# A change to a kernel

A Trainium2 kernel in Tile for eight cores. Each change is traced through the code before it is run; then its result is given, and at the end why.

## The inputs

From the reference program:

~~~python
D_MODEL = 1024
BATCH = 1
SEQ = 128
DEPTH = 2
DEC_BATCH = 1
DEC_SEQ = 1024
PAST_LEN = 256
GRID_W = 64
N_EVEN = (DEPTH + 1) // 2
N_ODD = DEPTH // 2
A_WIDTH = D_MODEL // 2
HEAD_DIM = 64
N_HEADS_A = A_WIDTH // HEAD_DIM
WIN_H_MAX = 8
WIN_W = 16
B_WIDTH = D_MODEL - A_WIDTH
POOL_WINDOWS = (2, 4, 8, 16)
N_POOL = len(POOL_WINDOWS)
POOL_GROUP = B_WIDTH // N_POOL
C_WIDTH = D_MODEL
CONV_K = 31
D_FF = 2816
FFN_CONV_K = 3
N_MOD = 6
Q_BLOCK = 128
EPS = 1e-6
NEG_INF = -1e30
kernel_name = "hybrid_natten_pool_conformer_dit_step"
_drawn_inputs = setup_float32
def setup_float32(seed: int = 0) -> dict:
    key = jax.random.key(0)
    ks = jax.random.split(key, 32)
    f32 = jnp.float32
    def nrm(k, shape, s):
        return jax.random.normal(k, shape, f32) * s
    def gain(k, shape):
        return 1.0 + 0.02 * jax.random.normal(k, shape, f32)
    D = D_MODEL
    return {
        "x_prompt": nrm(ks[0], (BATCH, SEQ, D), 1.0),
        "x_sample": nrm(ks[1], (DEC_BATCH, DEC_SEQ, D), 1.0),
        "cache_k": nrm(ks[2], (DEC_BATCH, N_EVEN, PAST_LEN, N_HEADS_A, HEAD_DIM), 1.0),
        "cache_v": nrm(ks[3], (DEC_BATCH, N_EVEN, PAST_LEN, N_HEADS_A, HEAD_DIM), 1.0),
        "c": nrm(ks[4], (DEC_BATCH, D), 1.0),
        "c_ctx": nrm(ks[5], (D,), 1.0),
        "norm_mix": gain(ks[6], (DEPTH, D)),
        "norm_ffn": gain(ks[7], (DEPTH, D)),
        "w_mod": nrm(ks[8], (DEPTH, D, N_MOD * D), 0.5 * D ** -0.5),
        "b_mod": nrm(ks[9], (DEPTH, N_MOD * D), 0.02),
        "w_in_ab": nrm(ks[10], (N_EVEN, D, 3 * A_WIDTH + B_WIDTH), D ** -0.5),
        "q_gain": gain(ks[11], (N_EVEN, HEAD_DIM)),
        "k_gain": gain(ks[12], (N_EVEN, HEAD_DIM)),
        "rpb": nrm(ks[13], (N_EVEN, N_HEADS_A, 2 * WIN_H_MAX - 1, 2 * WIN_W - 1), 0.1),
        "pool_w": nrm(ks[14], (N_EVEN, N_POOL, POOL_GROUP, POOL_GROUP), POOL_GROUP ** -0.5),
        "pool_scale": gain(ks[15], (N_EVEN, B_WIDTH)),
        "w_out_ab": nrm(ks[16], (N_EVEN, A_WIDTH + B_WIDTH, D), (A_WIDTH + B_WIDTH) ** -0.5),
        "conv_pw1": nrm(ks[17], (N_ODD, D, 2 * C_WIDTH), D ** -0.5),
        "conv_dw": nrm(ks[18], (N_ODD, CONV_K, C_WIDTH), CONV_K ** -0.5),
        "conv_dw_b": nrm(ks[19], (N_ODD, C_WIDTH), 0.02),
        "conv_ln_g": gain(ks[20], (N_ODD, C_WIDTH)),
        "conv_ln_b": nrm(ks[21], (N_ODD, C_WIDTH), 0.02),
        "conv_pw2": nrm(ks[22], (N_ODD, C_WIDTH, D), C_WIDTH ** -0.5),
        "ffn_w_in": nrm(ks[23], (DEPTH, D, 2 * D_FF), D ** -0.5),
        "ffn_conv_w": nrm(ks[24], (DEPTH, FFN_CONV_K, 2 * D_FF), FFN_CONV_K ** -0.5),
        "ffn_conv_b": nrm(ks[25], (DEPTH, 2 * D_FF), 0.02),
        "ffn_w_out": nrm(ks[26], (DEPTH, D_FF, D), D_FF ** -0.5),
    }
def setup_float32(seed=0):
    import zlib
    import numpy as np
    out = dict(_drawn_inputs(seed))
    spreads = {}
    factors = {'cache_k': 16.342,
     'cache_v': 14.204,
     'norm_mix': 2.806,
     'norm_ffn': 6.423,
     'q_gain': 8.0,
     'k_gain': 9.862,
     'rpb': 64.0,
     'pool_scale': 8.0,
     'conv_dw_b': 24.15,
     'conv_ln_g': 200.0,
     'conv_ln_b': 191.179,
     'ffn_conv_b': 7.008}
    for name, (base, spread) in spreads.items():
        noise = np.random.default_rng([zlib.crc32(name.encode()), seed]).standard_normal(out[name].shape)
        drawn = base * np.exp(spread * noise) if base else spread * noise
        out[name] = __import__('jax').numpy.asarray(drawn.astype(out[name].dtype))
    for name, factor in factors.items():
        out[name] = (out[name] * factor).astype(out[name].dtype)
    return out
def setup_inputs():
    return {k: jnp.asarray(v).astype(jnp.bfloat16) for k, v in setup_float32(0).items()}
~~~

## The kernel

This version passes the check below. Parts that the changes do not touch are left out, as marked.

~~~python
import contextlib
import ml_dtypes
import numpy as np
from concourse import bass, mybir
from concourse.expressions import smax, smin
BF = mybir.dt.bfloat16
F32 = mybir.dt.float32
A = mybir.AluOpType
AF = mybir.ActivationFunctionType
ET = mybir.EngineType
G = [list(range(8))]
EPS = 1e-6
NEG = -1e30
W = 148
WI = 146
# ... lines 16 to 31 left out
def band_tables():
    tab = np.zeros((4, 128, 6, 128), np.float32)
    def window(n, w):
        m = np.zeros((n, n), np.float64)
        for t in range(n):
            lo = min(max(t - w // 2, 0), n - 1)
            hi = min(max(t - w // 2 + w - 1, 0), n - 1)
# ... lines 39 to 79 left out
def kernel(tc, ins, outs):
# ... lines 81 to 93 left out
    def dep(inst, name, sync=True):
        cls = mybir.DependencyClass.Sync if sync else mybir.DependencyClass.NoSync
        tc.add_manual_dep(inst, name, mybir.DependencyInfo(cls, mybir.DependencyReason.DATA), reason="order")
    with contextlib.ExitStack() as es:
        P1 = es.enter_context(tc.sbuf_pool(name="persist", bufs=1))
        RING = es.enter_context(tc.sbuf_pool(name="ring", bufs=21))
        WK = es.enter_context(tc.sbuf_pool(name="work", bufs=3))
        psum = {}
        def psum_phase(name, **bufs):
# ... lines 103 to 105 left out
            pool = psum["es"].enter_context(tc.psum_pool(name=name, bufs=8, reuse_waits="tile"))
            psum["pool"] = pool
            psum["bufs"] = bufs
        def mm(shape, dt=F32, tag="mm"):
            return psum["pool"].tile(shape, dt, tag=tag, name=tag, bufs=psum["bufs"][tag])
        def P(shape, dt, name, tag=None):
            return P1.tile(shape, dt, name=name, tag=tag or name)
# ... lines 113 to 117 left out
        gates = []
# ... lines 119 to 133 left out
        def kchunk(src2d, c0, k0=0, nk=8):
            def f(t):
                cols = slice(c0, c0 + 256) if isinstance(c0, int) else bass.ds(c0, 256)
                v = src2d[k0 * 128 : (k0 + nk) * 128, cols].rearrange("(k p) n -> p k n", p=128)
                yield t[:, 0:nk, :], v
            return wload(f)
        def mchunk(l, c0, parts=1):
# ... lines 141 to 146 left out
        def rowset(name, n):
            t = P([n, 128], BF, "row_" + name)
            state = [0]
            def add(eng, key, ap2d):
# ... lines 151 to 163 left out
        one = P([128, 1], F32, "one")
# ... lines 165 to 189 left out
        ident = cb[:, 0:128]
# ... lines 191 to 233 left out
        def warm(n, cols=512):
            p = mm([128, 512], tag="mm" if "mm" in psum["bufs"] else "op")
            for _ in range(n):
                nc.tensor.matmul(p[:, 0:cols], ones128, ones[:, 0:cols], start=True, stop=True)
        warm(8)
        pars = {}
        def transpose_rows(name, t):
            n = t.shape[0]
            p = mm([128, n], BF, tag="mm" if "mm" in psum["bufs"] else "tp")
            nc.tensor.transpose(p[:], t[:], ident[0:n, 0:n])
# ... lines 244 to 246 left out
        def pcol(key, i=0, n=1):
            name, r = rows[key]
            return pars[name][:, r + i : r + i + n]
        sc = P([128, 2], BF, "sc")
        ce = P([128, 2], F32, "ce")
        snd1 = P([128, 8, 2, WI], BF, "snd1", tag="snd1")
# ... lines 253 to 257 left out
        nc.vector.tensor_scalar(out=ce[:], in0=cc_[:], scalar1=-1.0, scalar2=40.0, op0=A.mult, op1=A.min)
        nc.scalar.activation(ce[:], ce[:], AF.Exp)
        nc.scalar.activation(ce[:], ce[:], AF.Ln, bias=one[:])
        nc.scalar.activation(ce[:], ce[:], AF.Exp, scale=-1.0)
# ... lines 262 to 264 left out
        nc.vector.tensor_tensor(out=sc[:], in0=ce[:], in1=cc_[:], op=A.mult)
        def modmm(ps, i0, t, n=16):
# ... lines 267 to 274 left out
        def modsum(dst, every, bias, between=lambda: None):
            n = dst.shape[1]
            nc.vector.tensor_reduce(
                out=dst.rearrange("p j t -> p (j t)"),
                in_=every[:].rearrange("p r j t -> p (j t) r"),
                axis=mybir.AxisListType.X,
                op=A.add,
            )
            between()
            nc.vector.tensor_tensor(out=dst, in0=dst, in1=bias.unsqueeze(2).broadcast_to([128, n, 2]), op=A.add)
        def coll(dst, src, **kw):
            with tc.collective(replica_groups=G, shared_outs=[dst], sems=1) as cc:
                inc = cc.remote_dma_broadcast_einops(dst, src, remote_sem=cc.sems[0], **kw)
                cc.wait_inc(cc.sems[0], inc, acquire=[dst])
        def gather(dst, src, pat):
            coll(dst[:], src[:], repeat=pat)
        def a2a(dst, src):
            coll(dst[:], src[:], rearrange="R p S f -> S p R f")
        mod = [P([128, 48, 2], F32, "mod0"), P([128, 48, 2], F32, "mod1")]
        def winc(part):
            return [kchunk(ins["w_in_ab"][0], part * 512 + c * 256) for c in range(2)]
        psm = mm([128, 16, 2])
# ... lines 297 to 301 left out
        gather(every0, mine0, "R p j t -> S p R j t")
        x0 = P([128, 8, W], F32, "x0", tag="xa")
        xps = [mm([128, 2, W]) for _ in range(4)]
# ... lines 305 to 314 left out
        sqs = [WK.tile([128, 2, W], BF, tag="sq2", name="sq2", bufs=4) for _ in range(4)]
        for squares, copies in (((0, 1), ()), ((), (2, 3)), ((2, 3), ()), ((), (0, 1))):
            for k2 in squares:
                nc.scalar.activation(sqs[k2][:], xps[k2][:], AF.Square, scale=1.0 / 32)
# ... lines 319 to 321 left out
        ssn = mm([128, W])
        for i in range(8):
            nc.tensor.matmul(ssn[:], ones128, sqs[i // 2][:, i % 2, :], start=(i == 0), stop=(i == 7))
        def rsq(dst, src, e=eps):
            n = src.shape[-1]
            t = WK.tile([128, 296], F32, tag="lnv", name="lnv", bufs=2)
            tv = t[:, 0:n]
            nc.scalar.activation(tv, src, AF.Ln, bias=e[:])
            return nc.scalar.activation(dst, tv, AF.Exp, scale=-0.5)
# ... lines 331 to 333 left out
        xr = P([128, 8, W], F32, "xr0", tag="xA")
        def xnorm(k2, eng):
            eng.tensor_tensor(
                out=xr[:, 2 * k2 : 2 * k2 + 2, :],
                in0=x0[:, 2 * k2 : 2 * k2 + 2, :],
                in1=rs0[:].unsqueeze(1).broadcast_to([128, 2, W]),
                op=A.mult,
# ... lines 341 to 347 stand in the diff
        modsum(mod[0][:, 0:16, :], every0, pcol("b_mod0", 0, 16), lambda: xnorm(1, nc.vector))
        xnorm(2, nc.vector)
        def mod_scale(l, chunk, gname, name):
            t = P([128, 8, 2], F32, name)
            g = pcol(gname, 8 * l, 8).unsqueeze(2).broadcast_to([128, 8, 2])
            nc.vector.scalar_tensor_tensor(
                out=t[:], in0=mod[l][:, 8 * chunk : 8 * chunk + 8, :], scalar=1.0, in1=g, op0=A.add, op1=A.mult
# ... lines 355 to 362 left out
        cx = slice(130, 147)
        h0f = P([128, 8, 17], F32, "h0f")
        nc.vector.tensor_tensor(out=h0f[:], in0=xr[:, :, cx], in1=ctx_bc(A0, 0), op=A.mult)
        nc.vector.tensor_tensor(out=h0[:, :, cx], in0=h0f[:], in1=ctx_bc(mod[0], 0), op=A.add)
        hc_w = nc.gpsimd.tensor_tensor(out=hf[:, :, cx], in0=h0f[:], in1=ctx_bc(mod[0], 0), op=A.add)
        for t, src in (
# ... lines 369 to 371 left out
        ):
            dep(nc.gpsimd.dma_start(out=t[:], in_=src).ins, hc_w.ins.name)
        sx = slice(1, 130)
        for k in range(8):
            a_, b_ = A0[:, k, 0:1], mod[0][:, k, 0:1]
            if k % 2:
                nc.scalar.activation(h0[:, k, sx], xr[:, k, sx], AF.Identity, bias=b_, scale=a_)
            else:
                nc.vector.tensor_scalar(out=h0[:, k, sx], in0=xr[:, k, sx], scalar1=a_, scalar2=b_, op0=A.mult, op1=A.add)
        for k in range(8):
            a_, b_ = A0[:, k, 0:1], mod[0][:, k, 0:1]
            if k in (1, 4, 7):
                nc.scalar.activation(hf[:, k, sx], xr[:, k, sx], AF.Identity, bias=b_, scale=a_)
            else:
                e = nc.gpsimd if k in (2, 5) else nc.vector
                e.tensor_scalar(out=hf[:, k, sx], in0=xr[:, k, sx], scalar1=a_, scalar2=b_, op0=A.mult, op1=A.add)
            nc.vector.tensor_tensor(out=h0l[:, k, 1:147], in0=hf[:, k, 1:147], in1=h0[:, k, 1:147], op=A.subtract)
        rcv1 = P([128, 8, 2, WI], BF, "rcv1", tag="rcv1")
        sndv = P([128, 8, WI], BF, "sndv")
        rcvv = P([128, 8, WI], BF, "rcvv")
        rcv2 = P([128, 8, W], BF, "rcv2", tag="rcv2")
        kvall = P([128, 8, 128], BF, "kvall")
        everyb = P([128, 8, 32, 2], F32, "everyb", tag="Bf")
        qg = P([128, 1], F32, "qg")
        kg = P([128, 1], F32, "kg")
        def proj(chunks, hs, mids=None):
            ps = [mm([128, 2, WI]) for _ in range(2)]
# ... lines 399 to 414 left out
        def head_sq(ps):
            sq = WK.tile([128, 2, WI], BF, tag="qsq", name="qsq", bufs=4)
            nc.scalar.activation(sq[:], ps[:], AF.Square)
            return sq
        def head_scale(sq):
            s2 = mm([128, 2 * WI])
            nc.tensor.matmul(s2[:], blk, sq[:].rearrange("p j w -> p (j w)"), start=True, stop=True)
            rr = WK.tile([128, 2, WI], F32, tag="qr", name="qr", bufs=3)
# ... lines 423 to 425 left out
        def slots(t, pair, e, a):
            v = t[:, 4 * pair : 4 * pair + 4].rearrange("p (t e) a w -> p t e a w", e=2)
            return v[:, :, e, a, :]
        def vslots(pair, e):
            return sndv[:, 4 * pair : 4 * pair + 4, :].rearrange("p (t e) w -> p t e w", e=2)[:, :, e, :]
        def k_out(pair, ps, rr):
            for e in range(2):
                o = 64 * e
                w = nc.vector.scalar_tensor_tensor(
                    out=slots(snd1, pair, e, 1)[0:64],
# ... lines 436 to 438 left out
                    op0=A.mult,
                    op1=A.mult,
                )
            return w
        qf = [WK.tile([128, 2, WI], F32, tag="qf", name="qf", bufs=2) for _ in range(2)]
        def q_scale(pair, ps, rr):
            nc.vector.scalar_tensor_tensor(out=qf[pair][:], in0=ps[:], scalar=qg[:], in1=rr[:], op0=A.mult, op1=A.mult)
        def q_hi(pair, copy):
            for e in range(2):
                o = 64 * e
                copy[e](slots(snd1, pair, e, 0)[o : o + 64], qf[pair][o : o + 64])
        def q_lo(pair):
            for e in range(2):
                o, u = 64 * e, 64 - 64 * e
                w = nc.vector.tensor_tensor(
                    out=slots(snd1, pair, e, 0)[u : u + 64],
                    in0=qf[pair][o : o + 64],
                    in1=slots(snd1, pair, e, 0)[o : o + 64],
                    op=A.subtract,
                )
            return w
        def one(w, hs, mids=None):
            ps = mm([128, 2, WI])
# ... lines 462 to 482 left out
        nc.vector.tensor_scalar(out=qg[:], in0=pcol("q_gain"), scalar1=1.0, scalar2=None, op0=A.mult)
        nc.vector.tensor_scalar(out=kg[:], in0=pcol("k_gain"), scalar1=8.0, scalar2=None, op0=A.mult)
        def k_fin():
            krr = [head_scale(q) for q in ksq]
            for pair in range(2):
# ... lines 488 to 494 stand in the diff
        q1 = one(winq[1], (h0, h0l), {5: [lambda: q_fin(0, q0, q0sq)]})
        q1sq = head_sq(q1)
        snd_w = []
        def bias_tables():
            for j0, n in ((0, 8), (8, 7)):
                pm = mm([128, 8, 64])
                nc.tensor.matmul(pm[:, 0:n, :], flip, mraw[:, j0 : j0 + n, :], start=True, stop=False)
                nc.tensor.matmul(
                    pm[:, 0:n, :], ident, vneg_t.unsqueeze(1).broadcast_to([128, n, 64]), start=False, stop=True
                )
                for e in range(2):
                    h0_, h1_ = 64 * e, 64 * e + 64
                    copy = nc.scalar.copy if e else nc.vector.tensor_copy
                    copy(mbig[h0_:h1_, j0 + e : j0 + e + n, :], pm[h0_:h1_, 0:n, :])
            nc.gpsimd.tensor_copy(mint[0:64, 0:8, :], mbig[0:64, 3:11, :])
            nc.gpsimd.tensor_copy(mint[64:128, 1:9, :], mbig[64:128, 4:12, :])
            p = mm([128, 2, 128], BF)
            for t in range(2):
                nc.tensor.transpose(p[:, t, :], kc_raw[:, t].rearrange("p e d -> p (e d)"), ident)
            nc.scalar.copy(kch[:], p[:])
        cB = es.enter_context(contextlib.ExitStack())
        cc = cB.enter_context(
            tc.collective(
                replica_groups=G, shared_outs=[rcv1[:], rcvv[:], everyb[:], kvall[:], rcv2[:]], sems=4
            )
        )
        vps = proj(winv, (h0,), {2: [lambda: snd_w.append(q_fin(1, q1, q1sq))]})
        inc = cc.remote_dma_broadcast_einops(
            rcv1[:].rearrange("p r a f -> p r (a f)"),
            snd1[:].rearrange("p r a f -> p r (a f)"),
            remote_sem=cc.sems[0],
            rearrange="R p S f -> S p R f",
# ... lines 527 to 533 stand in the diff
                copy = nc.scalar.copy if e else nc.vector.tensor_copy
                copy(vslots(pair, e)[64:128], ps[64 * e : 64 * e + 64])
        pps = proj(winp, (h0,))
        pts = []
        for pair, ps in enumerate(pps):
# ... lines 539 to 544 stand in the diff
                nc.tensor.matmul(p2[:, j, :], poolw[:, 2 * pair + j, :], pt[:, j, :], start=True, stop=True)
            for j in range(2):
                t = 2 * pair + j
                for e in range(2):
                    o = 64 * e
                    dst, src, sc_ = vslots(pair, e)[0:64, j, :], p2[o : o + 64, j, :], pcol("pool_scale", t)[o : o + 64]
                    if pair:
# ... lines 552 to 562 stand in the diff
        woutc = []
        def woutchunk(c0):
            def f(t):
                v = ins["w_out_ab"][0, :, c0 : c0 + 256].rearrange("(w k p) n -> w p k n", w=2, p=64)
                yield t[0:64, :, :], v[0]
                yield t[64:128, :, :], v[1]
            return wload(f)
        for c in range(4):
            woutc.append(woutchunk(c * 256))
        for r0, r1 in ((0, 4), (4, 8)):
            nc.vector.tensor_copy(rcv1[64:128, r0:r1, 1, :], rcv1[0:64, r0:r1, 1, :])
        kk = rcv1[:, :, 1, :]
        qc = P([128, 8, 16], BF, "qc")
        kc = P([64, 8, 16], BF, "kc")
        vp = P([128, 8, 16], BF, "vp")
        nc.gpsimd.tensor_copy(qc[:], rcv1[:, :, 0, 130:146])
        nc.gpsimd.tensor_copy(kc[:], rcv1[0:64, :, 1, 130:146])
        nc.gpsimd.tensor_copy(vp[:], rcvv[:, :, 130:146])
        snd2 = P([128, 8, W], BF, "snd2", tag="snd2")
        for c0, c1 in ((0, 1), (129, 131), (147, 148)):
            nc.vector.memset(snd2[:, :, c0:c1], 0.0)
        vt = P([128, 9, 192], BF, "vt", tag="gt")
        nc.gpsimd.memset(vt[:, :, 128:192], 1.0)
        def blk_info(c):
            if c == 8:
                return None, 0, 0, 0, 128
            s0 = min(max(2 * c - 4, 0), 8) // 2
            interior = 2 <= c <= 5
            nk = 576 if interior else 512
            j0 = 0 if interior else 2 * s0 - 2 * c + 7
            return interior, s0, nk, j0, nk + 256
        def scores(c):
            interior, s0, nk, jb, tot = blk_info(c)
            sp = mm([128, 1024], tag="big")
# ... lines 597 to 602 left out
            q = rcv1[:, c, 0, 0:128]
            nc.tensor.matmul(sp[:, 0:512], ident, btab[:, jb : jb + 8, :], start=True, stop=False)
            nc.tensor.matmul(sp[:, 0:512], q, kk[:, s0 : s0 + 4, 0:128], start=False, stop=True)
            if interior:
                nc.tensor.matmul(sp[:, 512:576], ident, btab[:, 8, :], start=True, stop=False)
                nc.tensor.matmul(sp[:, 512:576], q, kk[:, s0 + 4, 0:64], start=False, stop=True)
            nc.tensor.matmul(sp[:, nk:tot], q, kch[:].rearrange("p t n -> p (t n)"), start=True, stop=True)
            return sp
        def rowmax(c, sp):
            nmx = WK.tile([128, 1], F32, tag="nmx", name="nmx")
            nc.vector.tensor_reduce(
                out=nmx[:], in_=sp[:, 0 : blk_info(c)[4]], axis=mybir.AxisListType.X, op=A.max, negate=True
            )
            return nmx
        def expo(c, sp, nmx):
            tot = blk_info(c)[4]
            pe = WK.tile([128, 832], BF, tag="pe", name="pe")
            nc.scalar.activation(pe[:, 0:tot], sp[:, 0:tot], AF.Exp, bias=nmx[:])
            return pe
        def pieces(c):
            interior, s0, nk, jb, tot = blk_info(c)
            if c == 8:
                return [(0, 128, vt[:, 8, 64:192])]
            out = [(i * 128, 128, vt[:, s0 + i, 64:192]) for i in range(4)]
            out += [(nk + 128 * t, 128, vcr[:, t, :]) for t in range(2)]
            if interior:
                out.append((512, 64, vt[0:64, s0 + 4, 64:192]))
            return out
        def transposes(c, pe):
            pc = pieces(c)
            n = len(pc)
            tp = mm([128, 7, 128], BF, "tp")
            for i, (o, m, _) in enumerate(pc):
                nc.tensor.transpose(tp[:, i, :], pe[:, o : o + 128], ident)
            return tp, n
        def spread(a, copy):
            tp, n = a
            pT = WK.tile([128, 7, 128], BF, tag="pT", name="pT", bufs=3)
            copy(pT[:, 0:n, :], tp[:, 0:n, :])
            return pT
        def weighted(c, pT, op):
            pc = pieces(c)
            for i, (o, m, v) in enumerate(pc):
                nc.tensor.matmul(op, v, pT[0:m, i, :], start=(i == 0), stop=(i == len(pc) - 1))
        def finish(op, dst):
            k = op.shape[1]
            ln = WK.tile([128, 2, 128], F32, tag="dln", name="dln", bufs=2)
            nc.scalar.activation(ln[64:128, 0:k], op[64:128], AF.Ln)
            den = WK.tile([64, 2, 128], F32, tag="den", name="den", bufs=2)
            nc.scalar.activation(den[:, 0:k], ln[64:128, 0:k], AF.Exp, scale=-1.0)
            o, r = op[0:64], den[:, 0:k]
            if dst.shape[-1] == 16:
                o = o.rearrange("p k (r c) -> p (k r) c", c=16)
                r = r.rearrange("p k (r c) -> p (k r) c", c=16)
            return nc.vector.tensor_tensor(out=dst, in0=o, in1=r, op=A.mult)
        def pooled(b0, b1, p):
            for b in range(b0, b1):
                if b == 8:
                    terms = [(8, 5)]
                elif b == 0:
                    terms = [(0, 3), (1, 2)]
                elif b == 7:
# ... lines 665 to 667 left out
                for i, (sb, bt) in enumerate(terms):
                    nc.tensor.matmul(
                        p[:, b - b0, :], vt[:, sb, 0:64], band[:, bt, :], start=(i == 0), stop=(i == len(terms) - 1)
                    )
        def values(c0, c1, copy):
            p = mm([128, 4, 128], BF, "tp")
            for b in range(c0, c1):
                src = rcvv[:, b, 0:128] if b < 8 else vp[:].rearrange("p r c -> p (r c)")
                nc.tensor.transpose(p[:, b - c0, :], src, ident)
            copy(vt[:, c0:c1, 0:128], p[:, 0 : c1 - c0, :])
        kvo = P([128, 128], BF, "kvo")
        sp, nm, pe_, pT, op = {}, {}, {}, {}, {}
        warm(2)
# ... lines 681 to 685 left out
        psb = mm([128, 32, 2], tag="op")
        modmm(psb, 0, wmb[0])
        for i in range(9):
# ... lines 689 to 691 left out
            tp = transposes(i, pe_[i])
            if i + 1 < 9:
                pe_[i + 1] = expo(i + 1, sp[i + 1], nm[i + 1])
            pT[i] = spread(tp, nc.scalar.copy if i in (1, 4, 7) else nc.vector.tensor_copy)
            if i == 0:
                values(0, 4, nc.vector.tensor_copy)
            if i == 1:
                values(4, 8, nc.scalar.copy)
            if i == 1:
# ... lines 701 to 719 stand in the diff
            for c in (i - 1,) if i < 8 else (7, 8):
                if c < 0:
                    continue
                if c % 2 == 0:
                    op[c // 2] = mm([128, 2, 128], tag="op")
# ... lines 725 to 727 left out
                if c == 8:
                    finish(op[4][:, 0:1, :], snd2[0:64, :, 131:147])
                elif c % 2:
                    finish(op[c // 2][:], snd2[0:64, c - 1 : c + 1, 1:129])
                if i == 8 and c == 7:
# ... lines 733 to 738 stand in the diff
            w = [
                nc.vector.tensor_copy(t[:, 1:8, 130:131], t[:, 0:7, 146:147]),
                nc.vector.tensor_copy(t[:, 0:7, 147:148], t[:, 1:8, 131:132]),
                nc.vector.tensor_copy(t[:, 0:7, 129:130], t[:, 1:8, 1:2]),
# ... lines 743 to 758 stand in the diff
        transpose_rows("c", rowc)
        fcw = []
        for l in range(2):
            ft = P([128, 176], F32, f"fcw{l}")
            p0 = mm([128, 176], BF)
            nc.tensor.transpose(p0[:, 0:128], fct[l][0][:], ident)
            nc.tensor.transpose(p0[:, 128:176], fct[l][1][:], ident[0:48, 0:48])
            nc.scalar.copy(ft[:], p0[:])
            fcw.append(ft)
        warm(4)
        modsum(mod[0][:, 16:48, :], everyb, pcol("b_mod0", 16, 32))
        A0f = mod_scale(0, 4, "norm_ffn", "A0f")
        class Norm:
            def __init__(self, Asc, l, bchunk, lo, hi, masked, name):
                self.A, self.lo, self.hi, self.n = Asc, lo, hi, hi - lo
                self.l, self.bc, self.masked, self.name = l, bchunk, masked, name
                self.Bf = P([128, 8, W], F32, "Bf_" + name, tag="Bf")
                for ty, s0, s1 in SEGS:
                    s0, s1 = max(s0, lo), min(s1, hi)
                    nc.gpsimd.tensor_copy(
                        self.Bf[:, :, s0:s1],
                        mod[l][:, 8 * bchunk : 8 * bchunk + 8, ty : ty + 1].broadcast_to([128, 8, s1 - s0]),
                    )
                if masked:
                    for i, c in enumerate(EDGES):
                        nc.gpsimd.tensor_scalar(
# ... lines 785 to 788 left out
                            op0=A.mult,
                        )
                self.xA = P([128, 8, W], F32, "xA_" + name, tag="xA")
                self.ss = None
                self.sq = []
            def feed(self, x, k):
                lo, hi, n = self.lo, self.hi, self.n
                if self.ss is None:
                    self.ss = mm([128, W])
                    if self.masked:
                        nc.tensor.matmul(self.ss[:, 0:n], ones[0:1, 0:128], emask[0:1, lo:hi], start=True, stop=False)
                sq = WK.tile([128, W], BF, tag="sqn", name="sqn", bufs=4)
# ... lines 801 to 819 stand in the diff
                    k, sq = self.sq.pop(0)
                    nc.tensor.matmul(
                        self.ss[:, 0 : self.n], ones128, sq[:, 0 : self.n],
                        start=(k == 0 and not self.masked), stop=(k == 7),
                    )
            def finish(self):
                lo, hi, n = self.lo, self.hi, self.n
# ... lines 827 to 830 left out
                for k0, k1 in ((0, 1), (1, 2), (6, 8), (2, 4), (4, 6)):
                    e = nc.gpsimd if k0 == 6 else nc.vector
                    sl = slice(k0, k1)
                    e.tensor_tensor(
                        out=self.xA[:, sl, lo:hi],
                        in0=self.xA[:, sl, lo:hi],
                        in1=rs[:, 0:n].unsqueeze(1).broadcast_to([128, k1 - k0, n]),
                        op=A.mult,
                    )
                    w = e.tensor_tensor(
                        out=h[:, sl, lo:hi], in0=self.xA[:, sl, lo:hi], in1=self.Bf[:, sl, lo:hi], op=A.add
                    )
                    if k0 == 6:
                        self.pool_w = w
                warm(6)
                return h
        def residual(dst, x, ps, m, l, chunk, plo, phi):
            for ty, s0, s1 in SEGS:
                s0, s1 = max(s0, plo), min(s1, phi)
                w = nc.vector.scalar_tensor_tensor(
                    out=dst[:, m, s0:s1],
                    in0=ps[:, s0 - plo : s1 - plo],
                    scalar=mod[l][:, 8 * chunk + m, ty : ty + 1],
                    in1=x[:, m, s0:s1],
                    op0=A.mult,
                    op1=A.add,
                )
            return w
        def group_mm(tiles, h, lo, hi, outer):
            ps = [mm([128, hi - lo]) for _ in tiles]
# ... lines 861 to 863 left out
            for k, i in order:
                w, c = tiles[i]
                nc.tensor.matmul(ps[i][:], w[:, k, c : c + 128], h[:, k, lo:hi], start=(k == 0), stop=(k == 7))
            return ps
        n_f0 = Norm(A0f, 0, 3, 0, W, True, "f0")
        x1 = P([128, 8, W], F32, "x1", tag="xb")
        for m in range(8):
            (ps,) = group_mm([(woutc[m // 2], (m % 2) * 128)], rcv2, 0, W, False)
            x1_w = residual(x1, x0, ps, m, 0, 2, 0, W)
            n_f0.feed(x1, m)
            n_f0.stat(2)
        def ffn(l, h, name, after, pre=()):
            pre = list(pre)
            fw = fcw[l]
            table(SILU, after)
            gt = P([128, 22, WI], BF, "gt_" + name, tag="gt")
            def gate_tile(mt, pa, pg):
# ... lines 881 to 887 stand in the diff
                    nc.vector.scalar_tensor_tensor(
                        out=t[:], in0=ps[:, 0:146], scalar=fw[:, ch : ch + 1], in1=t[:], op0=A.mult, op1=A.add
                    )
                    nc.vector.scalar_tensor_tensor(
# ... lines 892 to 898 stand in the diff
                return i
            for j in range(11):
                wa = pre.pop(0) if pre else kchunk(ins["ffn_w_in"][l], j * 256)
                wg = pre.pop(0) if pre else kchunk(ins["ffn_w_in"][l], 2816 + j * 256)
                if j == 0:
# ... lines 904 to 911 left out
            for mc in range(4):
                ws = [kchunk(ins["ffn_w_out"][l], mc * 256, kb, min(8, 22 - kb)) for kb in (0, 8, 16)]
                for sub in range(2):
                    ps = mm([128, WI])
# ... lines 916 to 918 left out
                            ws[k // 8][:, k % 8, sub * 128 : sub * 128 + 128],
                            gt[:, k, :],
                            start=(k == 0),
                            stop=(k == 21),
                        )
# ... lines 924 to 935 stand in the diff
        )
        cc.wait_inc(cc.sems[0], inc, acquire=[every1[:]])
        modsum(mod[1][:], every1, pcol("b_mod1", 0, 48))
        A1m = mod_scale(1, 1, "norm_mix", "A1m")
        A1f = mod_scale(1, 4, "norm_ffn", "A1f")
        n_m1 = Norm(A1m, 1, 0, 1, 147, False, "m1")
        wp = P([128, 4, 8], F32, "wp")
        wp_w = nc.gpsimd.memset(wp[:], 0.0)
        dep(wp_w.ins, n_f0.pool_w.ins.name)
# ... lines 945 to 953 stand in the diff
            out=dg[:],
            in0=i4.unsqueeze(1).broadcast_to([128, 32, 32]),
# ... lines 956 to 963 stand in the diff
        for m, ps in ffn(0, h, "f0", n_f0.last, pre0):
            x2_w = residual(x2, x1, ps, m, 0, 5, 1, 147)
            n_m1.feed(x2, m)
            n_m1.stat(1)
            if m == 2:
                for i in range(2):
                    w = nc.sync.dma_start(out=outs[2 + i][0, 0], in_=kvall[:, :, 64 * i : 64 * i + 64])
                    dep(w.ins, x2_w.ins.name)
        for i, c in enumerate((1, 128, 131, 146)):
            nc.vector.tensor_copy(snd3[:, :, 146 + i : 147 + i], x2[:, :, c : c + 1])
        wa1, wg1 = [], []
        for c in range(4):
            wa1.append(kchunk(ins["conv_pw1"][0], c * 256))
            wg1.append(kchunk(ins["conv_pw1"][0], 1024 + c * 256))
        h1 = n_m1.finish()
        table(SILU, n_m1.last)
        def glu(m, pa, pg):
            th = WK.tile([128, WI], F32, tag="th", name="th", bufs=2)
            t = nc.scalar.activation(th[:], pg[:], AF.Tanh, scale=0.5)
            return t, nc.vector.scalar_tensor_tensor(
                out=snd3[:, m, 0:146], in0=th[:], scalar=1.0, in1=pa[:], op0=A.add, op1=A.mult
            )
        ps = group_mm([(wa1[0], 0), (wg1[0], 0), (wa1[0], 128), (wg1[0], 128)], h1, 1, 147, True)
        glu(0, ps[0], ps[1])
        glu(1, ps[2], ps[3])
        for m in range(2, 8):
            o = (m % 2) * 128
            ps = group_mm([(wa1[m // 2], o), (wg1[m // 2], o)], h1, 1, 147, False)
            t_w, g_w = glu(m, ps[0], ps[1])
        table(LNEXP, t_w)
# ... lines 994 to 1019 stand in the diff
                (CB, 128, snd4[:, :, 131:147]),
            )[part]
            ps = mm([128, n])
            for i in range(8):
                for g in range(4):
                    nc.tensor.matmul(
                        ps[32 * g : 32 * g + 32, :],
                        dg[:, 8 * g + i, :],
                        Bg[:, g, t0 + 4 * i : t0 + 4 * i + n],
                        start=(i == 0),
# ... lines 1030 to 1043 stand in the diff
        halos(snd4)
        inc = cc.remote_dma_broadcast_einops(rcv4[:], snd4[:], remote_sem=cc.sems[2], rearrange="R p S f -> S p R f")
        cc.wait_inc(cc.sems[2], inc, acquire=[rcv4[:]])
        cC.close()
        warm(12)
        n_f1 = Norm(A1f, 1, 3, 0, W, True, "f1")
        for i, c in enumerate(EDGES):
            nc.gpsimd.tensor_copy(x2[:, :, c : c + 1], rcv4[:, :, 148 + i : 149 + i])
        mu = mm([128, W])
        for k in range(8):
            nc.tensor.matmul(mu[:], ones128, rcv4[:, k, 0:148], start=(k == 0), stop=(k == 7))
        mus = P([128, W], F32, "mus")
        nc.scalar.activation(mus[:], mu[:], AF.Copy, scale=1.0 / 1024)
        cen = P([128, 8, W], F32, "cen", tag="Bg")
        var = mm([128, W])
        for k2 in range(4):
            kk2 = slice(2 * k2, 2 * k2 + 2)
            e = nc.gpsimd if k2 == 3 else nc.vector
            e.tensor_tensor(
                out=cen[:, kk2, :],
                in0=rcv4[:, kk2, 0:148],
                in1=mus[:].unsqueeze(1).broadcast_to([128, 2, W]),
                op=A.subtract,
            )
            sq = WK.tile([128, 2, W], BF, tag="sq2", name="sq2", bufs=4)
            nc.scalar.activation(sq[:], cen[:, kk2, :], AF.Square, scale=1.0 / 32)
            for j in range(2):
                nc.tensor.matmul(var[:], ones128, sq[:, j, :], start=(k2 + j == 0), stop=(k2 + j == 4))
        warm(8)
# ... lines 1073 to 1076 left out
        for k2 in range(4):
            kk2 = slice(2 * k2, 2 * k2 + 2)
            nc.vector.tensor_tensor(
# ... lines 1080 to 1082 left out
                op=A.mult,
            )
            for k in (2 * k2, 2 * k2 + 1):
                last = nc.scalar.activation(
                    hc[:, k, :], cen[:, k, :], AF.Silu, bias=pcol("ln_b", k), scale=pcol("ln_g", k)
# ... lines 1088 to 1097 left out
        xo = P([128, 8, W], BF, "xo", tag="rcv2")
        xoc = P([128, 8, 16], BF, "xoc")
        chunks = {1: (0, 2), 3: (2, 4), 5: (4, 6), 6: (6, 7), 7: (7, 8)}
        alls, allc = {}, {}
        fours = P([32, 4, 8, 128], BF, "allc", tag="Bg")
        last_c = P([16, 8, 128], BF, "allc7", tag="snd2")
        for i, (m, tag) in enumerate(((1, "snd1"), (3, "rcv1"), (5, "xA"), (6, "Bf"), (7, "hl"))):
# ... lines 1105 to 1107 left out
        cc = es.enter_context(
            tc.collective(
                replica_groups=G, shared_outs=[t[:] for t in alls.values()] + [fours[:], last_c[:]], sems=5
            )
        )
        def emit(m):
            c0 = max(a for a, b in chunks.values() if a <= m)
            if m == c0:
                emit.s = WK.tile([128, 256], BF, tag="fin_s", name="fin_s", bufs=3)
            o = (m - c0) * 128
            p = mm([128, 128], BF)
            nc.tensor.transpose(p[:], xo[:, m, 1:129], ident)
            nc.scalar.copy(emit.s[:, o : o + 128], p[:])
            if m not in chunks:
                return
            n = m + 1 - c0
            p = mm([128, 128], BF)
            nc.tensor.transpose(p[0 : 16 * n, :], xoc[:, c0 : m + 1, :].rearrange("p m c -> p (m c)"), ident)
            fin_c = WK.tile([32, 128], BF, tag="fin_c", name="fin_c", bufs=3)
            nc.scalar.copy(fin_c[0 : 16 * n, :], p[0 : 16 * n, :])
            sem = cc.sems[list(chunks).index(m)]
            inc = cc.remote_dma_broadcast_einops(
                alls[m][:], emit.s[:, 0 : n * 128], remote_sem=sem, repeat="R p f -> S p R f"
            )
            inc += cc.remote_dma_broadcast_einops(
                allc[m], fin_c[0 : 16 * n, :], remote_sem=sem, repeat="R p f -> S p R f"
            )
            cc.wait_inc(sem, inc, acquire=[alls[m][:], allc[m]])
            f0, f1 = c0 * 128, (m + 1) * 128
            nc.sync.dma_start(out=outs[1][0, :, f0:f1].rearrange("(r p) f -> p r f", p=128), in_=alls[m][:])
            for i in range(n):
                nc.sync.dma_start(
                    out=outs[0][0, :, f0 + i * 128 : f0 + i * 128 + 128].rearrange("(r c) f -> c r f", c=16),
                    in_=allc[m][16 * i : 16 * i + 16],
# ... lines 1142 to 1148 stand in the diff
        psum["es"].close()
~~~

## The check

Each version is built for the chip and then run in the instruction-level simulator with its race detector on. The run must end, and the outputs must be finite and agree with the reference within bounds. A version can fail by a data race, a semaphore race, a deadlock, NaN or inf, wrong values, a read of memory that it has not written, or a refusal by the build. The simulator fills memory that was never written with NaN and refuses most reads of bytes that still belong to an earlier tile. Tile gives a tile its slot at its first write; tiles of one tag take their slots in the order in which the code first writes them, while other ready work may be reordered; a deadlock over slots is found when the kernel is built. The race detector takes semaphore waits and drains, with what follows from them, as order. Queue order serves between TensorE's matmuls and transposes, except in the row-tile case below; on another engine it does not order a compute instruction's write after an earlier compute instruction's read, whatever the distance. It also counts as data races, when nothing orders them, two engines on one PSUM bank and 32-partition quadrant, reads included; two matmuls from different row tiles of one tiling mode into one bank and quadrant; and two Pool instructions in which different Q7 cores both read or both write the same 16 partitions, the cores being counted from each operand's start partition. A wait on an engine's compute instruction covers its earlier compute instructions. Most reads of SBUF or PSUM bytes last written under another tensor's name are refused, padding included.

## Change 1, to the kernel above

~~~diff
--- before.py
+++ after.py
@@ -341,7 +341,7 @@
             )
         xnorm(3, nc.gpsimd)
         xnorm(0, nc.vector)
-        warm(6)
+        warm(9)
         band = P([128, 6, 128], BF, "band", tag="dg")
         edge = P([128, 4], F32, "edge")
         emask = P([1, W], BF, "emask")
@@ -488,7 +488,7 @@
                 k_out(pair, kps[pair], krr[pair])
         def q_fin(pair, ps, sq):
             q_scale(pair, ps, head_scale(sq))
-            q_hi(pair, (nc.gpsimd.tensor_copy, nc.scalar.copy))
+            q_hi(pair, (nc.gpsimd.tensor_copy, nc.scalar.copy if pair else nc.gpsimd.tensor_copy))
             return q_lo(pair)
         q0 = one(winq[0], (h0, h0l), {5: [k_fin]})
         q0sq = head_sq(q0)
@@ -527,7 +527,7 @@
         )
         cc.wait_inc(cc.sems[0], inc, acquire=[rcv1[:]])
         wmb = [mchunk(0, 2048)]
-        gates.append(snd_w[-1].ins.name)
+        gates.append(cc.last_trigger.ins.name)
         wmb.append(mchunk(0, 4096))
         for pair, ps in enumerate(vps):
             for e in range(2):
@@ -539,6 +539,7 @@
             pt = WK.tile([128, 2, WI], BF, tag="pt", name="pt", bufs=2)
             (nc.scalar.copy if pair else nc.vector.tensor_copy)(pt[:], ps[:])
             pts.append(pt)
+        bias_tables()
         for pair, pt in enumerate(pts):
             p2 = mm([128, 2, WI])
             for j in range(2):
@@ -552,11 +553,10 @@
                         nc.scalar.activation(dst, src, AF.Identity, scale=sc_)
                     else:
                         v_w = nc.vector.tensor_scalar(out=dst, in0=src, scalar1=sc_, scalar2=None, op0=A.mult)
-        bias_tables()
-        gates.append(v_w.ins.name)
         inc = cc.remote_dma_broadcast_einops(
             rcvv[:], sndv[:], remote_sem=cc.sems[1], rearrange="R p S f -> S p R f"
         )
+        gates.append(cc.last_trigger.ins.name)
         cc.wait_inc(cc.sems[1], inc, acquire=[rcvv[:]])
         wm1 = [mchunk(1, 2048 * j) for j in range(3)]
         psum_phase("psB", tp=2, op=2, big=2)
@@ -701,19 +701,6 @@
                 modmm(psb, 16, wmb[1])
                 mineb = P([128, 32, 2], F32, "mineb")
                 nc.vector.tensor_copy(mineb[:], psb[:])
-            if i == 2:
-                values(8, 9, nc.vector.tensor_copy)
-                p = mm([128, 64], BF, "tp")
-                nc.tensor.transpose(p[:], kc[:].rearrange("p r c -> p (r c)"), ident[0:64, 0:64])
-                nc.scalar.copy(kvo[:, 0:64], p[:])
-                nc.gpsimd.tensor_copy(kvo[:, 64:128], vt[:, 8, 64:128])
-                inc = cc.remote_dma_broadcast_einops(
-                    everyb[:], mineb[:], remote_sem=cc.sems[2], repeat="R p j t -> S p R j t"
-                )
-                inc += cc.remote_dma_broadcast_einops(
-                    kvall[:], kvo[:], remote_sem=cc.sems[2], repeat="R p f -> S p R f"
-                )
-                cc.wait_inc(cc.sems[2], inc, acquire=[everyb[:], kvall[:]])
             if i == 7:
                 pp = [mm([64, 4, 128], tag="big")]
                 pooled(0, 4, pp[0])
@@ -733,6 +720,19 @@
                     pp.append(mm([64, 5, 128], tag="big"))
                     pooled(4, 9, pp[1])
                     nc.scalar.copy(snd2[64:128, :, 131:147], pp[1][:, 4, :].rearrange("p (r c) -> p r c", c=16))
+            if i == 5:
+                values(8, 9, nc.scalar.copy)
+                p = mm([128, 64], BF, "tp")
+                nc.tensor.transpose(p[:], kc[:].rearrange("p r c -> p (r c)"), ident[0:64, 0:64])
+                nc.scalar.copy(kvo[:, 0:64], p[:])
+                nc.gpsimd.tensor_copy(kvo[:, 64:128], vt[:, 8, 64:128])
+                inc = cc.remote_dma_broadcast_einops(
+                    everyb[:], mineb[:], remote_sem=cc.sems[2], repeat="R p j t -> S p R j t"
+                )
+                inc += cc.remote_dma_broadcast_einops(
+                    kvall[:], kvo[:], remote_sem=cc.sems[2], repeat="R p f -> S p R f"
+                )
+                cc.wait_inc(cc.sems[2], inc, acquire=[everyb[:], kvall[:]])
         nc.vector.tensor_copy(snd2[64:128, 4:8, 1:129], pp[1][:, 0:4, :])
         ordered.close()
         def halos(t):
@@ -743,16 +743,18 @@
                 nc.vector.tensor_copy(t[:, 1:8, 0:1], t[:, 0:7, 128:129]),
             ]
             gates.extend(i.ins.name for i in w)
-        pre0 = [kchunk(ins["ffn_w_in"][0], c + 256 * j) for j in range(5) for c in (0, 2816)]
+        pre0 = [kchunk(ins["ffn_w_in"][0], c + 256 * j) for j in range(4) for c in (0, 2816)]
         assert not smalls
         halos(snd2)
         inc = cc.remote_dma_broadcast_einops(rcv2[:], snd2[:], remote_sem=cc.sems[3], rearrange="R p S f -> S p R f")
         cc.wait_inc(cc.sems[3], inc, acquire=[rcv2[:]])
         cB.close()
+        gates.clear()
         gates.append(cc.last_trigger.ins.name)
         psum_phase("psC", mm=8)
         psb1 = mm([128, 48, 2])
         for j in range(3):
+            warm(2)
             modmm(psb1, 16 * j, wm1[j])
         mineb1 = P([128, 48, 2], F32, "mineb1")
         nc.scalar.copy(mineb1[:], psb1[:])
@@ -801,19 +803,11 @@
                 nc.scalar.activation(sq[:, 0:n], x[:, k, lo:hi], AF.Square, scale=1.0 / 32)
                 for ty, s0, s1 in SEGS:
                     s0, s1 = max(s0, lo), min(s1, hi)
-                    if ty == 0 and k % 2:
-                        nc.scalar.activation(
-                            self.xA[:, k, s0:s1], x[:, k, s0:s1], AF.Identity, scale=self.A[:, k, ty : ty + 1]
-                        )
-                        continue
-                    e = nc.gpsimd if ty == 0 else nc.vector
-                    e.tensor_scalar(
-                        out=self.xA[:, k, s0:s1],
-                        in0=x[:, k, s0:s1],
-                        scalar1=self.A[:, k, ty : ty + 1],
-                        scalar2=None,
-                        op0=A.mult,
-                    )
+                    dst, src, a = self.xA[:, k, s0:s1], x[:, k, s0:s1], self.A[:, k, ty : ty + 1]
+                    if ty == (k + 1) % 2:
+                        nc.scalar.activation(dst, src, AF.Identity, scale=a)
+                    else:
+                        nc.gpsimd.tensor_scalar(out=dst, in0=src, scalar1=a, scalar2=None, op0=A.mult)
                 self.sq.append((k, sq))
             def stat(self, keep):
                 while len(self.sq) > keep:
@@ -881,7 +875,7 @@
                 cv = []
                 for half, ps in ((0, pa), (1, pg)):
                     ch = half * 22 + mt
-                    t = WK.tile([128, WI], BF, tag=f"cv{half}", name="cv")
+                    t = WK.tile([128, WI], BF, tag=f"cv{half}", name="cv", bufs=6)
                     nc.scalar.activation(
                         t[:], ps[:, 1:147], AF.Identity, bias=fw[:, 132 + ch : 133 + ch], scale=fw[:, 44 + ch : 45 + ch]
                     )
@@ -892,7 +886,7 @@
                         out=t[:], in0=ps[:, 2:148], scalar=fw[:, 88 + ch : 89 + ch], in1=t[:], op0=A.mult, op1=A.add
                     )
                     cv.append(t)
-                sl = WK.tile([128, WI], BF, tag="sl", name="sl")
+                sl = WK.tile([128, WI], BF, tag="sl", name="sl", bufs=5)
                 i = nc.scalar.activation(sl[:], cv[0][:], AF.Silu)
                 e = nc.vector if mt == 21 else nc.gpsimd
                 e.tensor_tensor(out=gt[:, mt, :], in0=sl[:], in1=cv[1][:], op=A.mult)
@@ -924,12 +918,14 @@
                     yield 2 * mc + sub, ps
         h = n_f0.finish()
         snd3 = P([128, 8, 150], BF, "snd3", tag="snd1")
-        rcv3 = P([128, 8, 150], BF, "rcv3", tag="rcv1")
+        rcv3 = P([128, 8, 22], BF, "rcv3", tag="rcv1")
         rcv4 = P([128, 8, 152], BF, "rcv4", tag="rcv2")
         every1 = P([128, 8, 48, 2], F32, "every1", tag="xs_in")
+        SB, CB = 0, 1056
+        Bg = P([128, 4, 1216], BF, "Bg")
         cC = es.enter_context(contextlib.ExitStack())
         cc = cC.enter_context(
-            tc.collective(replica_groups=G, shared_outs=[every1[:], rcv3[:], rcv4[:]], sems=3)
+            tc.collective(replica_groups=G, shared_outs=[every1[:], rcv3[:], rcv4[:], Bg[:]], sems=3)
         )
         inc = cc.remote_dma_broadcast_einops(
             every1[:], mineb1[:], remote_sem=cc.sems[0], repeat="R p j t -> S p R j t"
@@ -945,9 +941,10 @@
         for g in range(4):
             for s in range(4):
                 n = 8 if s < 3 else 7
+                q = (g + s) % 4
                 src = pcol("dw", 0, 31)[32 * g : 32 * g + 32, s : s + 4 * n - 3 : 4]
                 nc.gpsimd.tensor_scalar(
-                    out=wp[32 * s : 32 * s + 32, g, 0:n], in0=src, scalar1=0.5, scalar2=None, op0=A.mult
+                    out=wp[32 * q : 32 * q + 32, g, 0:n], in0=src, scalar1=0.5, scalar2=None, op0=A.mult
                 )
         dg = P([128, 32, 32], BF, "dg")
         nc.gpsimd.tensor_tensor(
@@ -956,8 +953,6 @@
             in1=wp[:].rearrange("p g i -> p (g i)").unsqueeze(2).broadcast_to([128, 32, 32]),
             op=A.mult,
         )
-        SB, CB = 0, 1056
-        Bg = P([128, 4, 1216], BF, "Bg")
         for c0, c1 in ((0, 15), (1036, CB + 15), (CB + 140, 1216)):
             dep(nc.gpsimd.memset(Bg[:, :, c0:c1], 0.0).ins, wp_w.ins.name, sync=False)
         x2 = P([128, 8, W], F32, "x2", tag="xa")
@@ -994,26 +989,37 @@
         wp2 = [kchunk(ins["conv_pw2"][0], c * 256) for c in range(2)]
         gates.append(g_w.ins.name)
         wp2 += [kchunk(ins["conv_pw2"][0], 512 + c * 256) for c in range(2)]
-        inc = cc.remote_dma_broadcast_einops(rcv3[:], snd3[:], remote_sem=cc.sems[1], rearrange="R p S f -> S p R f")
-        cc.wait_inc(cc.sems[1], inc, acquire=[rcv3[:]])
+        own = [Bg[32 * g : 32 * g + 32, g, SB + 15 : SB + 15 + 1024] for g in range(4)]
+        inc = 0
+        for g in range(4):
+            inc += cc.remote_dma_broadcast_einops(
+                own[g].rearrange("p (r f) -> p r f", r=8),
+                snd3[32 * g : 32 * g + 32, :, 0:128],
+                remote_sem=cc.sems[1],
+                rearrange="R p S f -> S p R f",
+            )
+        inc += cc.remote_dma_broadcast_einops(
+            rcv3[:], snd3[:, :, 128:150], remote_sem=cc.sems[1], rearrange="R p S f -> S p R f"
+        )
+        cc.wait_inc(cc.sems[1], inc, acquire=own + [rcv3[:]])
         warm(9)
         snd4 = P([128, 8, 152], BF, "snd4", tag="snd2")
         for c0, c1 in ((0, 1), (129, 131), (147, 152)):
             nc.vector.memset(snd4[:, :, c0:c1], 0.0)
         engs = (nc.vector.tensor_copy, nc.scalar.copy, nc.vector.tensor_copy, nc.gpsimd.tensor_copy)
         for part in range(3):
+            lo, hi = ((0, 544), (544, 1040), (0, 0))[part]
             for g in range(4):
+                gp = slice(32 * g, 32 * g + 32)
                 for s in range(4):
-                    gp, sp_ = slice(32 * g, 32 * g + 32), slice(32 * s, 32 * s + 32)
+                    q = (g + s) % 4
+                    qp = slice(32 * q, 32 * q + 32)
                     if part == 2:
-                        dst = Bg[sp_, g, CB + 15 - s : CB + 143 - s].rearrange("p (r t) -> p r t", t=16)
-                        src = rcv3[gp, :, 130:146]
-                    else:
-                        r0, r1 = ((0, 5), (5, 8))[part]
-                        o = SB + 15 - s
-                        dst = Bg[sp_, g, o + 128 * r0 : o + 128 * r1].rearrange("p (r t) -> p r t", t=128)
-                        src = rcv3[gp, r0:r1, 0:128]
-                    engs[s](dst, src)
+                        dst = Bg[qp, g, CB + 15 - s : CB + 143 - s].rearrange("p (r t) -> p r t", t=16)
+                        engs[s](dst, rcv3[gp, :, 2:18])
+                    elif s:
+                        a, b = max(lo, 15 - s), min(hi, 1039 - s)
+                        engs[(s + 3 * (g % 2)) % 4](Bg[qp, g, SB + a : SB + b], Bg[gp, g, SB + a + s : SB + b + s])
             t0, n, dst = (
                 (SB, 512, snd4[:, 0:4, 1:129]),
                 (SB + 512, 512, snd4[:, 4:8, 1:129]),
@@ -1030,14 +1036,12 @@
                         stop=(i == 7),
                         tile_position=(0, 32 * g),
                     )
-            nc.vector.tensor_scalar(
-                out=dst,
-                in0=ps[:].rearrange("p (r t) -> p r t", r=dst.shape[1]),
-                scalar1=pcol("dw_b", 0),
-                scalar2=None,
-                op0=A.add,
-            )
-        for i, (c, d) in enumerate(((147, 1), (146, -1), (149, 1), (148, -1))):
+            src = ps[:].rearrange("p (r t) -> p r t", r=dst.shape[1])
+            if part == 1:
+                nc.scalar.activation(dst, src, AF.Identity, bias=pcol("dw_b", 0))
+            else:
+                nc.vector.tensor_scalar(out=dst, in0=src, scalar1=pcol("dw_b", 0), scalar2=None, op0=A.add)
+        for i, (c, d) in enumerate(((19, 1), (18, -1), (21, 1), (20, -1))):
             dst = snd4[:, 1:8, 148 + i : 149 + i] if d == 1 else snd4[:, 0:7, 148 + i : 149 + i]
             src = rcv3[:, 0:7, c : c + 1] if d == 1 else rcv3[:, 1:8, c : c + 1]
             nc.gpsimd.tensor_copy(dst, src)
@@ -1142,7 +1146,7 @@
                 )
         for m, ps in ffn(1, h, "f1", n_f1.last):
             residual(xo, x3, ps, m, 1, 5, 1, 147)
-            nc.gpsimd.tensor_copy(xoc[:, m, :], xo[:, m, 131:147])
+            nc.vector.tensor_copy(xoc[:, m, :], xo[:, m, 131:147])
             if m:
                 emit(m - 1)
         emit(7)
~~~

### Trace

**Step 1. Hunks in order.**
- `warm(6)` becomes `warm(9)`: one "mm" tile.
- `q_hi` for pair 0: the e=1 copy goes to Pool.
- After the rcv1 send, and after the rcvv send, the gate becomes `cc.last_trigger`.
- `bias_tables()` moves ahead of the `p2` matmuls (tag "mm").
- The kv/everyb block moves from i==2 to i==5; `values(8, 9)` copies on ScalarE.
- `pre0` shrinks from 10 chunks to 8; `gates.clear()` after `cB`; `warm(2)` inside the `modmm` loop.
- `feed`: the scaling goes to ScalarE and Pool.
- `cv` gets 6 buffers, `sl` 5.
- `rcv3` is [128,8,22]; `Bg` is created before `cC` and joins `shared_outs`.
- `wp` uses q=(g+s)%4.
- `own[g]` inside `Bg` receives the main data; the shifted copies run Bg to Bg.
- The bias of part 1 goes to ScalarE; the edge columns are renumbered; the `xoc` copy goes to VectorE.

**Step 2. `q_hi` and `bias_tables`.** Pool now copies `qf[0][64:128]` into `snd1[64:128]`. Both are in SBUF, so Pool may touch them. `q_lo` reads that slot afterwards in the code, so the dependency is tracked. In `bias_tables`, the `pts` copies are issued before it, so the `pps` banks have their readers already. Eight "mm" slots, if phase A has eight, are not pinned by anything printed; that phase's count is left out. `p2` takes its slot after `pm`, `pm` and `p`, each of which has a printed reader. No wait cycle shows.

**Step 3. Gates.** Could a gated load feed the trigger it waits for? The rcv1 trigger reads `snd1`, built from `winq` and its kin. The second `wmb` chunk feeds only `psb` at i=1. The rcvv trigger reads `sndv`, and `wm1` feeds `psb1` in psC. Neither closes a loop. `pre0` is already taken when `gates.clear()` runs, and the new gate is the trigger of cB's last send. The body of `wload` is left out.

**Step 4. Moved block.** Trips: i=1 writes `mineb`; i=5 now reads it; i=7 calls `pooled(0, 4)`, whose blocks stop short of 8; i=8 calls `pooled(4, 9)` and `weighted` for c=8, which need `vt[:, 8]`. The i=5 write precedes both. The two "tp" tiles in the block have ScalarE readers at once. psB holds 2 + 2 + 2·2 = 8 banks, unchanged. The `kvo` copy on Pool reads `vt`, which is SBUF. sems[2] is still waited before `everyb` and `kvall` are used.

**Step 5. `modmm` with `warm(2)`.** The warm tile is a different slot from `psb1`, and two live tiles do not share a bank, so `start=True` there clears no bits of `psb1`. Closed.

**Step 6. `feed`.** k=0: ty 1 on ScalarE, ty 0 on Pool. k=1: ty 0 on ScalarE, ty 1 on Pool. k=7 matches k=1. Every segment is written once; `x` and `xA` are SBUF. The space growth is 3·2·292 + 2·292 = 2336 bytes per partition before padding; the total cannot be formed from the printed lines.

**Step 7. Convolution values.** `own[g]` puts time t of group g at column 15+t of quadrant g. For tap s, `Bg[qp, a:b]` copies columns a+s to b+s, so time t lies at 15-s+t, the old layout with quadrants permuted. `wp[32*q]` carries the same permutation, and contraction over 128 partitions ignores their order if each quadrant holds the same identity; `i4` itself is defined in lines left out.
Part 0: matmuls read up to 28+512 = 540, and copies reach 544, reading to 547.
Part 1: a=544, b=min(1040, 1039-s), so s=1 ends at 1038 and s=3 at 1036; reads go to 1052, covered by the memset from 1036.
Part 2: `rcv3[.., 2:18]` equals old 130:146; reads end at 1056+156 = 1212, below 1216. Edge columns 147, 146, 149, 148 minus 128 give 19, 18, 21, 20. Values hold.

**Step 8. Engines of the copies.** In parts 0 and 1, for even g, s=1,2,3 go to ScalarE, VectorE, Pool; for odd g, to VectorE, ScalarE, VectorE. Pool copies start at multiples of 32 over 32 partitions, so each half-block belongs to the same counted core. The 128-partition memset uses other cores, so it needs an order against such a Pool copy even where no bytes meet; where its bytes meet a copy's, the write-after-write pair is local and tracked. The part 1 bias on ScalarE reads PSUM behind the matmuls and is legal.

**Step 9. Who writes `Bg` before the wait?** The pad memsets run over all 128 partitions: columns [0,15), [1036,1071), [1196,1216). The arrivals write [15,1039) of quadrant g in plane g. These meet in columns 1036, 1037 and 1038, the last three times of the block from core 7. Before the change every `Bg` writer was local, so those three columns were ordered by tracked dependencies. Now one writer is another core's DMA.

**Step 10. Is the memset ordered before core 7's write?** The memset stands after `tc.collective(... Bg[:])` is entered and after the `every1` send and wait. Its only printed manual edge is `dep(..., wp_w.ins.name, sync=False)`, Pool order after `wp`. `cc.wait_inc(cc.sems[1], inc, acquire=own + [rcv3[:]])` orders this core's later accesses, not the arrival against the memset. Core 7's send needs its own `snd3`, hence `every1` from all cores; this core's `every1` trigger reads only `mineb1` and does not depend on the memset. If readiness of `Bg` is signalled on entry or at the first trigger, nothing carries "memset done" to core 7. In time the memset comes a whole FFN earlier, so values would be right, but a detector that takes only semaphores and drains sees no order. When the ready signals are issued is not printed; the Trainium skill does not say.

**Step 11. Remaining places.** Quadrant memsets outside `own` meet no arrival. `cen` and `fours` reuse tag "Bg" later, after the matmul readers. The `xoc` copy on VectorE follows `residual` under tracking.

**Step 12. Forecast.** Values, slots and gates hold. The one serious place is `memset(Bg[:, :, 1036:...])` against the remote write ending at column 1039, unordered across cores on the printed lines. A data race is the likely first failure, with doubt left over when readiness is signalled.

Verdict before the run: it fails with a data race (chance of passing: 42 in 100).

### Result

The version failed with a data race.

~~~text
concourse.bass_interp.WorkerRaceCondition: Worker process crashed during simulation: 3 (exit code 1), 5 (exit code 1), 6 (exit code 1), 7 (exit code 1)
Worker 3 raised bass_rust.RaceCondition: Multi-core race on Bg_1269: prior op issued by core 2, current op issued by core 0 (detected on core 2)
WRITE(Bg_1269) without proper synchronization with prior op WRITE(Bg_1269) which is core 2 Pool instruction #58, but this WRITE is only synchronized with core 2 Pool instructions through #56.
The two writes touch different bytes of one aligned 4-byte SBUF block, which the hardware read-modify-writes as a unit.
Prior Instruction I-1304 :  PL Memset out=[dt.bfloat16@Bg_1269_set:[[4864, 128], [1216, 4], [1, 15]]] mode=Const constant=0  layer=timed_kernel
Current Instruction I-2464 :  PL RemoteDMABroadcastHostgenTriggerAnt wait:S[DVE_88]>=257 out=[dt.bfloat16@Bg_1269_set+15:[[4864, 32], [1, 1024]]] in=[dt.bfloat16@snd3_1265_set:[[1200, 32], [150, 8], [1, 128]]] contiguous_bytes=256 remote_sem=107 remote_sem_name=collective_6_88 local_sem_update=SyncUpdate(sync_type='semaphore', id=131, ant_name='DMAHOSTGEN2_88', update_mode='sem-add-imm', update_value=16, update_reg=None) src_stride_d=300 src_stride_i=262144 src_stride_j=0 dst_stride_s=256 dst_stride_i=262144 dst_stride_j=0 dim_i=32 dim_j=1 dst_shared=False cce=0 cce_dtype=0 replica_group_size= [cut]
Prior Instruction Traceback:
File "kernel.py", line 957, in kernel
dep(nc.gpsimd.memset(Bg[:, :, c0:c1], 0.0).ins, wp_w.ins.name, sync=False)
Current Instruction Traceback:
File "kernel.py", line 995, in kernel
inc += cc.remote_dma_broadcast_einops(
~~~

## Trying a fix

Step 10 found it: the Bg memset is unordered with arrivals. The message's pair is the [0, 15) memset, core 2's Pool #58, against core 0's write from +15: elements 14 and 15 share a 4-byte block. Synchronization reaches only #56. All three memsets must precede the collective's entry.

~~~diff
--- before.py
+++ after.py
@@ -924,4 +924,6 @@
         SB, CB = 0, 1056
         Bg = P([128, 4, 1216], BF, "Bg")
+        for c0, c1 in ((0, 15), (1036, CB + 15), (CB + 140, 1216)):
+            dep(nc.gpsimd.memset(Bg[:, :, c0:c1], 0.0).ins, n_f0.pool_w.ins.name, sync=False)
         cC = es.enter_context(contextlib.ExitStack())
         cc = cC.enter_context(
@@ -954,6 +956,4 @@
             op=A.mult,
         )
-        for c0, c1 in ((0, 15), (1036, CB + 15), (CB + 140, 1216)):
-            dep(nc.gpsimd.memset(Bg[:, :, c0:c1], 0.0).ins, wp_w.ins.name, sync=False)
         x2 = P([128, 8, W], F32, "x2", tag="xa")
         for m, ps in ffn(0, h, "f0", n_f0.last, pre0):
~~~

With the memsets written before the collective takes Bg as a shared output, its readiness should follow them, so every peer's push is ordered after them, at columns 14 and 15 and at 1036 to 1038. The new edge to n_f0.pool_w points backwards and closes no cycle; no space is added. The doubt is a later race in the Bg to Bg copies, or another fault of this large change that this one hid. Chance of passing: 77 in 100.

The patched version passed the check.

The run confirms that memsets written before the collective are ordered before the arrivals: columns 1036 to 1038 still overlap and were accepted. The patched version was not run on a chip. The patch cures the fault. "All three memsets must precede the collective's entry" is too wide: [1196, 1216) meets no arrival. Readiness of all four shared outputs may now wait for them, and their order after `wp` is given up.

## Why change 1 failed

The memsets stood after the collective had taken `Bg`, and nothing that the peers' sends wait for was ordered after them. `cc.wait_inc` declares that the semaphore will gain a count and orders this core's later accesses to the acquired buffers, so here it tells no sender that a memset is done; the rule comes from the tools' source. Before the change only local instructions wrote `Bg`, under tracking. A chip can be harmed: a core that lagged would zero core 7's columns 1036 to 1038. At the reported pair the message says that the 4-byte block is read, modified and written as a unit, so a memset that overlaps the arrival can lose column 15. The FFN before the send makes that improbable; not run.

The trace in hindsight. Steps 9 and 10 decided it: remote writes into `Bg` against a memset that no sender is ordered after.

False: step 12, "The one serious place" is the right edge. Column 14 (bytes 28 to 29) shares the block 28 to 31 with column 15, and this is the pair reported, with core 0 as sender, not core 7. Step 9 was incomplete: it named only 1036 to 1038; that overlap is real but was not the one reported. Step 11's sentence on the memsets outside `own` holds for the other quadrants of each plane, where nothing arrives, but it does not clear column 14 in the receiving quadrant.

The failing run settles the open doubt of step 10: the senders had no order after the memset. The patched version adds that a memset placed before the collective is covered, though the point where readiness is signalled is not printed. Steps 2, 3 and 7 rested partly on left-out lines (phase A's bank count, `wload`, `i4`).

To carry over. When a locally written buffer becomes a remote destination, check that every local initialisation that meets an arrival is ordered before something that the peers' sends wait for, such as this collective's readiness, and compare the edges of local and remote writes in 4-byte blocks, not only in elements.
